# A change to a kernel

A Trainium2 kernel in raw Bass. Each change is traced through the code before it is run; then its result is given, and at the end why.

## The inputs

From the reference program:

~~~python
D_MODEL = 1024
BATCH = 1
SEQ = 256
DEPTH = 2
HEAD_DIM = 64
NSA_HEADS = 4
DIFF_HEADS = 4
FOX_HEADS = 8
NSA_WIDTH = NSA_HEADS * HEAD_DIM
DIFF_WIDTH = DIFF_HEADS * HEAD_DIM
FOX_WIDTH = FOX_HEADS * HEAD_DIM
MIX_WIDTH = NSA_WIDTH + DIFF_WIDTH + FOX_WIDTH
NSA_KV_HEADS = 1
NSA_GROUP = NSA_HEADS // NSA_KV_HEADS
NSA_BRANCHES = 3
CMP_BLOCK = 32
CMP_STRIDE = 16
CMP_HIDDEN = 256
SLC_BLOCK = 64
SLC_TOPK = 16
WINDOW = 512
DIFF_QK_DIM = HEAD_DIM // 2
DIFF_V_DIM = HEAD_DIM
D_FF = 2752
PLE_DIM = 256
ROPE_THETA = 10000.0
QUERY_BLOCK = 128
SLC_QUERY_BLOCK = 32
LN_EPS = 1e-5
NEG_BIG = -1e30
DEEPNORM_ALPHA = (2.0 * DEPTH) ** 0.25
DEEPNORM_BETA = (8.0 * DEPTH) ** -0.25
IN_SPLITS = (
    NSA_WIDTH,
    6 * NSA_KV_HEADS * HEAD_DIM,
    NSA_BRANCHES * NSA_HEADS,
    2 * DIFF_HEADS * DIFF_QK_DIM,
    2 * DIFF_HEADS * DIFF_QK_DIM,
    DIFF_HEADS * DIFF_V_DIM,
    FOX_WIDTH, FOX_WIDTH, FOX_WIDTH,
    FOX_HEADS,
)
IN_COLS = sum(IN_SPLITS)
N_MOD = 9
def setup_inputs(seed=0):
    out = dict(first_inputs(seed))
    for name, value in second_inputs(seed + 1).items():
        if name != "x":
            out[name + "_2"] = value
    return out
def setup_inputs(seed=0):
    import zlib
    import numpy as np
    out = dict(_drawn_inputs(seed))
    spreads = {}
    factors = {'fox_b_f': 51.448,
     'nsa_pos_k': 200.0,
     'nsa_pos_v': 200.0,
     'nsa_phi_k1': 28.798,
     'nsa_phi_k2': 28.361,
     'diff_lambda': 5.678,
     'diff_subln_g': 176.418,
     'ple_b_gate': 22.853,
     'conv_pw1_b_2': 8.0,
     'conv_dw_b_2': 6.09,
     'conv_ln_g_2': 3.005,
     'conv_ln_b_2': 8.0,
     'conv_pw2_b_2': 5.129,
     'attn_sink_2': 8.0,
     'nsa_phi_v1': 3.256,
     'nsa_phi_v2': 2.95}
    for name, (base, spread) in spreads.items():
        noise = np.random.default_rng([zlib.crc32(name.encode()), seed]).standard_normal(out[name].shape)
        drawn = base * np.exp(spread * noise) if base else spread * noise
        out[name] = __import__('jax').numpy.asarray(drawn.astype(out[name].dtype))
    for name, factor in factors.items():
        out[name] = (out[name] * factor).astype(out[name].dtype)
    return out
~~~

## The kernel

This version passes the check below. Parts that the changes do not touch are left out, as marked.

~~~python
import math
from contextlib import ExitStack
import numpy as np
import concourse.bass as bass
from concourse import mybir
P = 128
D = 1024
KT = D // P
S = 256
ST = S // P
DEPTH = 2
FF = 2816
FT = FF // P
Q = 512
RING = 11
STEPS = 11
LOOPS = FT // STEPS
AHEAD = 8
GROUPS = 18
NEG = -1e30
ALPHA = (2.0 * DEPTH) ** 0.25
CMP_BLOCK, CMP_STRIDE = 32, 16
# ... lines 23 to 30 stand in the diff
PITCH = 32
F32 = mybir.dt.float32
F32R = mybir.dt.float32r
# ... lines 34 to 49 left out
    at, place = 0, {}
# ... lines 51 to 57 left out
    def put(name, a, rows=slice(0, P)):
# ... lines 59 to 87 left out
    seen = (ends[None, None, :] <= np.arange(S).reshape(ST, P).T[:, :, None])
# ... lines 89 to 115 left out
def by_k(w):
    return w.reshape(-1, P, w.shape[1]).transpose(1, 0, 2)
def stream():
# ... lines 119 to 128 left out
    fills = [("ada", l, g, 8, True) for l in range(DEPTH) for g in range(GROUPS)][::-1]
    for l in range(DEPTH):
# ... lines 131 to 133 left out
        yield from (("tile", ("w_in", l), t, 2, t == T_FORGET) for t in range(2, 18))
        yield from (("values", ("w_v", l), t, 4, False) for t in range(3))
        yield ("tile", ("w_v", l), 6, 2, False)
# ... lines 137 to 143 stand in the diff
        yield fills.pop()
        yield ("ple_proj", l, 0, 4, True)
        yield ("tile", ("ple", l), 0, 8, False)
        yield from (("tile", ("ple", l), t, 2, False) for t in range(4, KT))
# ... lines 148 to 161 stand in the diff
            yield from tiles(("pw2", 0), KT)
            yield fills.pop()
        else:
            yield ("tile", ("qk", 0), 0, 4, False)
            yield from (("tile", ("qk", 0), t, 2, False) for t in range(2, 10))
# ... lines 167 to 172 stand in the diff
def raw_quarters():
    return [raw for _, _, _, n, raw in stream() for _ in range(n)]
def lay_weights(inp):
    def matrix(key):
        kind, l = key
        if kind == "w_in":
# ... lines 179 to 182 left out
            last = np.zeros((D, P), np.float32)
# ... lines 184 to 201 left out
    def gate_up(key):
        kind, l = key
        if kind in ("ffn1", "ffn2"):
            out = []
            for n in ("gate", "up"):
                w = np.zeros((D, FF), np.float32)
                a = inp[f"{kind}_w_{n}"][l]
                w[:, :a.shape[1]] = a
                out.append(w)
            return out
        w = inp["conv_pw1_w_2"][0] if kind == "conv" else inp[f"{kind[:4]}_wi_2"][l]
        h = w.shape[1] // 2
        return [w[:, :h], w[:, h:]]
    def down(key):
        kind, l = key
        if kind in ("ffn1", "ffn2"):
# ... lines 218 to 225 left out
    at = 0
    held = {}
    def once(what, key, make):
        if held.get(what, (None,))[0] != key:
            held[what] = (key, make())
        return held[what][1]
    for kind, key, t, n, _ in items:
# ... lines 233 to 238 stand in the diff
        elif kind == "tile":
            w = once("tile", key, lambda: by_k(matrix(key)))
            parts = [w[:, 4 * a:4 * a + 4, i * P:i * P + P].reshape(P, -1) for a in range(2) for i in range(t, t + n // 2)]
        elif kind == "values":
            parts = [once("values", key, lambda: by_k(matrix(key)))[:, :, 2 * t * P:2 * t * P + 2 * P].reshape(P, -1)]
        elif kind == "ada":
            parts = [once("ada", key, lambda: by_k(inp["ada_w_2"][key]))[:, :, t * Q:t * Q + Q].reshape(P, -1)]
        elif kind == "phi":
            parts = [np.concatenate([inp[m][key].reshape(CMP_BLOCK, 64, HID).transpose(1, 0, 2)
                                     for m in ("nsa_phi_k1", "nsa_phi_v1")], axis=0).reshape(P, -1)]
        elif kind == "phi2":
            k2, v2 = by_k(inp["nsa_phi_k2"][key]), by_k(inp["nsa_phi_v2"][key])
            parts = [np.concatenate([k2, k2], axis=2).reshape(P, -1), np.zeros((P, Q - 2 * P), np.float32), v2.reshape(P, -1)]
        else:
            parts = [by_k(inp["ple_w_proj"][key]).reshape(P, -1)]
# ... lines 254 to 264 left out
        self.at = {}
    def __call__(self, sem, n=1):
        self.at[sem.name] = self.at.get(sem.name, 0) + n
        return self.at[sem.name]
    def now(self, sem):
        return self.at.get(sem.name, 0)
def build(nc, weights, consts, x_in, ctx_in, p_in, out, n_quarters):
    place, width = columns()
    RAW = raw_quarters()
    FILLS = DEPTH * GROUPS
    with ExitStack() as stack:
# ... lines 276 to 279 left out
        ps = stack.enter_context(nc.psum_tensor("ps", [P, 8, 512], F32))
        raw = sb("raw", [P, RING, Q])
        high = sb("high", [P, RING, Q])
        low = sb("low", [P, RING, Q])
# ... lines 284 to 290 left out
        gated = sb("gated", [P, 2, 512])
        std = sb("std", [P, 512])
        row_buf = sb("row_buf", [P, Q])
        mods_raw = sb("mods_raw", [P, NMOD, KT, 2])
# ... lines 295 to 336 left out
        tmp = gated
        square = hidden
        wide = hidden[:, KT:2 * KT, :]
# ... lines 340 to 345 stand in the diff
        def c(name, rows=slice(0, P)):
            s, w = place[name]
            return cst[rows, s:s + w]
        def r(ap):
            return ap.bitcast(F32R)
        landed = [sem(f"quarter_landed{i}") for i in range(RING)]
# ... lines 352 to 354 left out
        quarter_done = sem("quarter_done")
        high_ready = sem("high_ready")
        low_ready = sem("low_ready")
# ... lines 358 to 370 left out
        sig_ready = sem("sig_ready")
# ... lines 372 to 378 left out
        conv_taken = sem("conv_taken")
        side_product = sem("side_product")
        side_added = sem("side_added")
# ... lines 382 to 428 left out
        rows_taken = sem("rows_taken")
        rows_turned = sem("rows_turned")
        cols_taken = sem("cols_taken")
# ... lines 432 to 460 left out
            e.finish()
# ... lines 462 to 468 stand in the diff
            return ps[:, 4 + b, :].rearrange("p (t s) -> p t s", t=2)
        def halves(T):
# ... lines 471 to 500 left out
        JOBS = mixer_jobs()
# ... lines 502 to 534 left out
        class PE:
# ... lines 536 to 547 left out
            def mm(self, out, lhsT, rhs, first, last, **kw):
                return nc.tensor.matmul(out, lhsT, rhs, start=first, stop=last, **kw)
# ... lines 550 to 555 left out
            def quarter(self, lap=None):
                q, lo = self.q, self.split + 1
                assert not RAW[q]
                self.pe.wait_ge(low_ready, lo if lap is None else lap * (4 * STEPS) + lo)
# ... lines 560 to 562 left out
            def raw_quarter(self):
                q = self.q
                assert RAW[q]
                self.pe.wait_ge(landed[q % RING], 16 * (q // RING + 1))
                self.q += 1
# ... lines 568 to 575 stand in the diff
                        for n, (o, first) in enumerate(outs):
                            if i == 0:
                                quarters.append(self.quarter(lap))
                            if coming and n == 0:
                                self.pe.wait_ge(in_ready, coming[k])
                            h, lo = quarters[n]
                            w = (h[:, i * P:i * P + P], lo[:, i * P:i * P + P])
                            m = self.mm3(o, w, self.z(k, slice(0, T)), first and k == 0, k == KT - 1, skip_group_check=True)
                            if i == 3:
                                self.done(m)
            def tile(self, o, T, lap=None, coming=None):
                self.group([(o, True)], T, lap, coming)
            def gate_up(self, j, T):
                if T == 512:
                    return [(ps[:, 2 * (j % 4) + g, :], True) for g in range(2)]
                return [(ps[:, j % 4, g * S:g * S + S], g == 0) for g in range(2)]
# ... lines 592 to 648 left out
            def stats(self, T, bank, ready, per, src):
                for k in range(KT):
                    if k % 2 == 0:
                        self.pe.wait_ge(ready, self.seen(ready, per))
                    m = self.mm(ps[:, bank, 0:T], c("mean"), src[:, k, 0:T], k == 0, k == KT - 1)
                m.then_inc(stat_ready, 1)
            def turn_rows(self, bank):
                if self.turns == self.fills:
                    return
                if self.turns:
                    self.pe.wait_ge(cols_taken, self.turns)
                self.turns += 1
                self.pe.wait_ge(rows_taken, self.turns)
                for i in range(4):
                    m = self.mm(ps[:, bank, 2 * i:2 * i + 2], row_buf[:, i * P:i * P + P], c("row_sel"), True, True)
                m.then_inc(rows_turned, 1)
            def fill(self, rows=4, cols=6):
                self.turn_rows(cols)
                if self.fills == 0:
                    self.pe.wait_ge(cs_ready, 1)
                for k in range(KT):
                    w = self.raw_quarter()
                    strip = slice(32 * (k % 4), 32 * (k % 4) + 32)
                    self.done(self.mm(ps[strip, rows, :], cs[:, k, :], w, k < 4, k >= 4))
                self.fills += 1
            def fills_out(self):
                if self.fills:
                    self.pe.wait_ge(rows_taken, self.fills)
                if self.turns:
                    self.pe.wait_ge(cols_taken, self.turns)
# ... lines 679 to 684 left out
            def pre_norm(self, T, n, l):
# ... lines 686 to 691 stand in the diff
                    for k in (6, 7):
                        self.stat(T, 0, sq_ready, square, k, False)
                if self.turns < fills_before(l, n):
                    self.turn_rows(3)
                assert self.turns >= fills_before(l, n)
            def ple(self, l):
# ... lines 698 to 706 left out
                coming = self.coming_input(S)
                self.fills_out()
                self.group([(ps[:, d, 0:S], True) for d in range(4)], S, coming=coming)
                for d in range(4, KT):
                    self.pe.wait_ge(sig_ready, self.seen.now(sig_ready) + d - 3)
# ... lines 712 to 716 left out
            def mixer(self, l):
# ... lines 718 to 783 left out
                self.mm(ps[:, 4, 0:NC], c("swap64"), kc[:], True, True).then_inc(kc_swapped, 1)
                pe.wait_ge(kc_ready, seen(kc_ready, 2))
                pe.wait_ge(val_ready, seen(val_ready, 1))
                for t in range(ST):
                    for h in (0, 2, 1, 3):
                        q = slice(64 * (h % 2), 64 * (h % 2) + 64)
# ... lines 790 to 801 stand in the diff
                m.then_inc(cmp_out, 1)
                pe.wait_ge(forget_low, seen(forget_low, 2))
# ... lines 804 to 810 stand in the diff
                    pair = (first, first + 1)
                    t = JOBS[first][0]
                    kw = (t + 1) * P
                    own = slice(t * P, t * P + P)
                    for m in range(2):
                        for n, (a, b) in enumerate(((zh, zh), (zl, zh), (zh, zl))):
                            for j in pair:
                                qt, kt, p0, wd, _, _ = JOBS[j][1][m]
                                rows = slice(p0, p0 + wd)
                                self.mm(ps[:, score_bank(j), m * S:m * S + kw], r(halves_at(a, qt)[rows, 0, own]), r(halves_at(b, kt)[rows, 0, 0:kw]),
                                        m == 0 and n == 0, False, skip_group_check=True)
                    for j in pair:
                        for m in range(2):
                            p0, wd, _, fh = JOBS[j][1][m][2:]
                            rows = slice(p0, p0 + wd)
# ... lines 826 to 828 left out
                    for j in pair:
                        both = ps[:, score_bank(j), :].rearrange("p (m k) -> p m k", m=2)[:, :, t * P:kw]
                        self.mm(both, r(ident_r[:]), r(low_r[:].unsqueeze(1).broadcast_to([P, 2, P])), False, True,
                                skip_group_check=True).then_inc(score_ready, 1)
                def blocks(j):
# ... lines 834 to 840 stand in the diff
                    h, lo = self.quarter()
                    for t in rows:
# ... lines 843 to 889 left out
            def conv(self):
                pe, seen = self.pe, self.seen
                coming = self.coming_input(512)
# ... lines 893 to 900 stand in the diff
                self.fill(6, 7)
                self.stats(512, 1, sq_ready, 1, square)
                self.fill(6, 7)
                coming = self.coming_input(S)
                self.fills_out()
                self.square_product(512, coming)
            def attention(self):
                pe, seen = self.pe, self.seen
                self.fills_out()
# ... lines 910 to 912 left out
                pe.wait_ge(in_ready, seen.now(in_ready))
# ... lines 914 to 928 left out
                for n in range(4):
                    self.mm(ps[:, n, :], c("swapax"), q_at[:, 2 * n:2 * n + 2, :], True, True).then_inc(swapped, 1)
                self.mm(ps[:, 4, :], c("swapax"), k_at[:, :, 0:S], True, True).then_inc(swapped, 1)
# ... lines 932 to 937 left out
                def scores(first):
                    pair = (first, first + 1)
                    for n, (a, b) in enumerate(((zh, zh), (zl, zh), (zh, zl))):
                        for j in pair:
                            t, p, g, i = JOBS2[j]
                            rows = slice(64 * i, 64 * i + 64)
# ... lines 944 to 946 left out
                    for j in pair:
                        t = JOBS2[j][0]
                        self.mm(ps[:, score_bank(j), P:2 * P] if t == 0 else ps[:, score_bank(j), 0:P], r(ident_r[:]), r((low_r if t == 0 else high_r)[:]),
                                False, True, skip_group_check=True).then_inc(score_ready, 1)
                def v_of(j, kb, v):
# ... lines 952 to 958 stand in the diff
                    self.stat(S, 0, sq_ready, square, k, False)
        @block.tensor
        def _(pe):
            stages(PE(pe))
        class Act:
# ... lines 964 to 971 left out
            def f(self, out, in_, func, **kw):
                return nc.scalar.activation(out, in_, func, **kw)
            def start(self):
                self.act.wait_ge(x_landed, 16)
            def high(self, lap=None):
                q, act = self.s, self.act
                self.s += 1
                if q >= len(RAW) or RAW[q]:
                    return
                self.n += 1
                at = 16 * (q // RING + 1)
                act.wait_ge(landed[q % RING], at if lap is None else lap * (16 * 4) + at)
                at = q - RING + 1 + RING
                act.wait_ge(quarter_done, at if lap is None else lap * (4 * STEPS) + at)
                self.f(r(high[:, q % RING, :]), raw[:, q % RING, :], ACT.Copy).then_inc(high_ready, 1)
            def ahead(self, n=0):
                while self.s < self.q + n + AHEAD:
                    self.high()
            def used(self, n):
                self.ahead(n)
                self.q += n
                self.act.wait_ge(quarter_done, self.q + RING)
# ... lines 994 to 1035 left out
            def take_rows(self):
                if self.taken == self.fills:
                    return
                self.act.wait_ge(quarter_done, self.rows_at + RING)
                if self.taken:
                    self.act.wait_ge(rows_turned, self.taken)
                self.taken += 1
                self.f(row_buf[:], ps[:, self.rows_bank, :], ACT.Copy).then_inc(rows_taken, 1)
            def fill(self, rows=4, cols=6):
                self.take_rows()
                self.q += KT
                self.rows_at, self.rows_bank = self.q, rows
                self.fills += 1
# ... lines 1049 to 1108 left out
            def mixer(self, l):
# ... lines 1110 to 1126 left out
                self.f(fl[:, 1, :], fl[:, 1, :], ACT.Ln, bias=c("eps", slice(0, 8))[:, 3:4]).then_inc(forget_act, 1)
# ... lines 1128 to 1146 left out
                self.f(kc[:], ps[:, 3, 0:NC], ACT.Copy).then_inc(kc_raw, 1)
                self.q += 1
# ... lines 1149 to 1161 stand in the diff
                        self.f(probs[:, b, m * S:m * S + (t + 1) * P], ps[:, score_bank(j), m * S:m * S + (t + 1) * P], ACT.Exp,
                               bias=neg_max[:, j, m:m + 1], accum_out=sums[:, j, m:m + 1]).then_inc(exp_done, 1)
# ... lines 1164 to 1169 stand in the diff
                self.ahead(4)
                for n in range(4, 16, 4):
                    self.act.wait_ge(quarter_done, self.q + n + RING)
# ... lines 1173 to 1183 left out
            def turn_heads(self):
                act, seen = self.act, self.seen
                for t in range(ST):
                    for b in range(2):
                        act.wait_ge(heads_turned, seen(heads_turned))
                        self.f(r(zh[:, 4 * b:4 * b + 4, t * P:t * P + P]), ps[:, 2 * t + b, :].rearrange("p (k q) -> p k q", k=4),
# ... lines 1190 to 1219 stand in the diff
                    act.wait_ge(dev_ready, seen(dev_ready))
                    self.f(square[:, k:k + 2, :], conv_out[:, k:k + 2, :], ACT.Square).then_inc(sq_ready, 1)
                self.take_rows()
                act.wait_ge(stat_ready, seen(stat_ready, 2))
                self.f(std[:], ps[:, 1, :], ACT.Sqrt, bias=c("eps")[:, 2:3]).then_inc(std_ready, 1)
                self.fill(6, 7)
                for k in range(KT):
                    act.wait_ge(scaled_ready, seen(scaled_ready))
                    self.f(conv_out[:, k, :], conv_out[:, k, :], ACT.Silu, bias=c("conv_ln_b")[:, k:k + 1]).then_inc(act_step, 1)
# ... lines 1229 to 1232 left out
            def attention(self):
# ... lines 1234 to 1256 left out
                def exps(j, b):
                    self.f(probs[:, b, :], ps[:, score_bank(j), :], ACT.Exp, bias=neg_max[:, j, 0:1], accum_out=sums[:, j, 0:1]).then_inc(exp_done, 1)
# ... lines 1259 to 1265 stand in the diff
                act, seen = self.act, self.seen
                for k in range(KT):
# ... lines 1268 to 1270 left out
                self.f(std[:, 0:S], ps[:, 0, 0:S], ACT.Sqrt, bias=c("eps")[:, 2:3]).then_inc(std_ready, 1)
        @block.scalar
        def _(act):
            stages(Act(act))
        class Dve:
# ... lines 1276 to 1283 left out
            def start(self):
                v = self.dve
                nc.vector.memset(gated[:, :, :], 0.0).then_inc(hidden_ready, RING)
                nc.vector.memset(forget_r[:], 0.0).then_inc(forget_cleared, 1)
                nc.vector.memset(row_buf[:, :], 0.0).then_inc(quarter_done, RING)
# ... lines 1289 to 1296 left out
            def low(self, lap=None):
                q = self.s
                self.s += 1
                if q >= len(RAW) or RAW[q]:
                    return
                self.n += 1
                self.dve.wait_ge(high_ready, self.n if lap is None else lap * (4 * STEPS) + self.n)
                self.tt(r(low[:, q % RING, :]), raw[:, q % RING, :], high[:, q % RING, :], ALU.subtract).then_inc(low_ready, 1)
            def ahead(self, n=0):
                while self.s < self.q + n + AHEAD:
                    self.low()
            def used(self, n):
                self.ahead(n)
                self.q += n
                self.dve.wait_ge(quarter_done, self.q + RING)
            def tt(self, out, a, b, op):
                return nc.vector.tensor_tensor(out, a, b, op)
            def stt(self, out, a, s, b, op0, op1):
                return nc.vector.scalar_tensor_tensor(out, a, s, b, op0, op1)
# ... lines 1316 to 1325 left out
            def ffn(self, T, rms=False):
# ... lines 1327 to 1331 left out
                with v.Fori(0, LOOPS) as i:
                    for j in range(STEPS):
# ... lines 1334 to 1337 left out
                        self.tt(h[:, i, j, 0:T], gated[:, j % 2, 0:T], up, ALU.mult).then_inc(hidden_ready, 1)
# ... lines 1339 to 1352 left out
            def y_wait(self, T, d):
                if self.by_tile:
                    self.used(2 if T == 512 else 4)
                elif d % 4 == 3:
                    self.dve.wait_ge(quarter_done, self.q - (2 if d == 3 else 0) + RING)
                else:
                    self.dve.wait_ge(y_ready, self.seen(y_ready))
            def take_cols(self, bank):
                if self.taken == self.fills:
                    return
                g = self.taken % GROUPS
                self.taken += 1
                self.dve.wait_ge(rows_turned, self.taken)
                nc.vector.tensor_copy(mods_raw[:].rearrange("p a k c -> p (a k c)")[:, 8 * g:8 * g + 8], ps[:, bank, 0:8]).then_inc(cols_taken, 1)
                if g % 2 == 1:
                    self.dve.wait_ge(cols_taken, self.taken)
# ... lines 1369 to 1374 stand in the diff
                b = c(f"ada_b{l}")[:, at * KT:at * KT + KT].unsqueeze(2).broadcast_to([P, KT, 2])
                i = self.tt(mods[:, at], mods_raw[:, at], b, ALU.add)
# ... lines 1377 to 1384 left out
            def post_norm(self, scale, eps, g, b):
                v, seen = self.dve, self.seen
                for n in range(4):
                    self.y_wait(S, 2 * n + 1)
                    self.stt(wide[:, 2 * n:2 * n + 2, 0:S], x[:, 2 * n:2 * n + 2, 0:S], scale, y_bank(n), ALU.mult, ALU.add).then_inc(z_ready, 1)
# ... lines 1390 to 1400 left out
                for m in range(KT + 2):
                    if m < KT:
                        self.stt(x[:, m, 0:S], wide[:, m, 0:S], g[:, m:m + 1], rstd[:, 0:S], ALU.mult, ALU.mult).then_inc(scaled_ready, 1)
# ... lines 1404 to 1459 left out
            def mixer(self, l):
# ... lines 1461 to 1512 left out
                self.tt(kc[:], kc[:], kc_t[:], ALU.add).then_inc(kc_ready, 1)
                v.wait_ge(cmp_scores, seen(cmp_scores))
                add = c("cmp_add").rearrange("p (t c) -> p t c", t=ST).unsqueeze(2).broadcast_to([P, ST, 2, NC])
# ... lines 1516 to 1524 left out
                for t in range(ST):
# ... lines 1526 to 1536 stand in the diff
                                cmp_s[:, 4 * t:4 * t + 4].unsqueeze(2).broadcast_to([P, 4, 64]), ALU.mult)
# ... lines 1538 to 1543 left out
                def take(j, b):
                    t, maps, kind, at = JOBS[j]
# ... lines 1546 to 1556 left out
                    if kind in ("fox", "diff0"):
                        self.tt(dst, src, cf, ALU.mult).then_inc(out_taken, 1)
                    else:
                        half = tmp[:, 0, 0:P].rearrange("p (m d) -> p m d", m=2)
                        self.tt(half, src, cf, ALU.mult).then_inc(out_taken, 1)
# ... lines 1562 to 1572 left out
                nc.vector.tensor_reduce(rms[:].rearrange("p (t h) -> p t h", t=ST), sq, AX.X, ALU.add).then_inc(rms_in, 1)
                v.wait_ge(rms_act, seen(rms_act))
                self.link(nc.vector.reciprocal(rms[:], rms[:]))
                for t in range(ST):
# ... lines 1577 to 1582 stand in the diff
                v, seen = self.dve, self.seen
                for t in range(ST):
                    for b in range(2):
                        v.wait_ge(heads_ready, seen(heads_ready))
                        rows = slice(t * P, t * P + P)
                        self.tt(r(zl[:, 4 * b:4 * b + 4, rows]), ps[:, 2 * t + b, :].rearrange("p (k q) -> p k q", k=4),
                                zh[:, 4 * b:4 * b + 4, rows], ALU.subtract).then_inc(in_ready, 1)
# ... lines 1590 to 1606 left out
            def residual(self, T, g):
# ... lines 1608 to 1610 left out
                for k, h, cols in pieces(T):
                    if h == 0 and (T == 512 or k % 2 == 0):
                        self.y_wait(T, k if T == 512 else k + 1)
                    self.stt(x[:, k, cols], y_tile(T, k)[:, cols], mods[:, g, k, h:h + 1], x[:, k, cols], ALU.mult, ALU.add).then_inc(res_ready, 1)
                v.wait_ge(res_ready, seen(res_ready, KT * T // S))
            def conv(self):
# ... lines 1617 to 1622 left out
                def gate(n):
                    v.wait_ge(sig_ready, seen(sig_ready))
# ... lines 1625 to 1653 stand in the diff
                for k in range(0, KT, 2):
                    self.tt(conv_out[:, k:k + 2, :], conv_out[:, k:k + 2, :], ps[:, 0, :].unsqueeze(1).broadcast_to([P, 2, 512]), ALU.subtract).then_inc(dev_ready, 1)
                self.fill(6, 7)
                v.wait_ge(dev_ready, seen(dev_ready, 4))
                seen(stat_ready)
                v.wait_ge(std_ready, seen(std_ready))
                self.link(nc.vector.reciprocal(rstd[:], std[:]))
                for k in range(KT):
                    self.stt(conv_out[:, k, :], conv_out[:, k, :], c("conv_ln_g")[:, k:k + 1], rstd[:], ALU.mult, ALU.mult).then_inc(scaled_ready, 1)
                self.fill(6, 7)
                for k in range(KT):
                    v.wait_ge(norm_ready, seen(norm_ready))
                    self.tt(r(zl[:, k, :]), conv_out[:, k, :], zh[:, k, :], ALU.subtract).then_inc(in_ready, 1)
                self.ahead()
                self.link(self.tt(cmp_s[:], c("pw2_b"), mods[:, 5, :, 0], ALU.mult))
# ... lines 1669 to 1673 left out
            def low_by_pool(self, n):
                for q in range(self.q, self.q + n):
                    assert not RAW[q] and q >= self.s - n
                    if q >= self.s:
                        self.n += 1
                self.s = max(self.s, self.q + n)
            def attention(self):
# ... lines 1681 to 1696 left out
                def maxima(j, b):
# ... lines 1698 to 1700 left out
                    self.ts(neg_max[:, j, 0:1], coef[:, j, 0:1], c("sink")[:, h:h + 1], -1.0, ALU.max, ALU.mult).then_inc(max_ready, 1)
                def copy(j, b):
                    nc.vector.tensor_copy(probs_t[:, b, :], ps[:, 3 + b, :]).then_inc(probs_t_ready, 1)
                def take(j, b):
# ... lines 1705 to 1709 left out
                    v.wait_ge(out_ready, seen(out_ready))
# ... lines 1711 to 1716 stand in the diff
                v, seen = self.dve, self.seen
# ... lines 1718 to 1723 left out
        def _(dve):
            stages(Dve(dve))
        @block.gpsimd
        def _(pool):
            pool.dma_start(ple_p[:], p_in).then_inc(rest_landed, 16)
            pool.dma_start(x[:, :, S:512], ctx_in).then_inc(rest_landed, 16)
            first = 0
            for kind, key, _, n, _ in stream():
# ... lines 1732 to 1749 stand in the diff
                    if t == 0:
# ... lines 1751 to 1758 stand in the diff
            pool.wait_ge(stored, 16)
# ... lines 1760 to 1779 left out
~~~

## The check

Each version is built for the chip and then run in the instruction-level simulator with its race detector on. The run must end, and the outputs must be finite and agree with the reference within bounds. A version can fail by a data race, a semaphore race, a deadlock, NaN or inf, wrong values, a read of memory that it has not written, or a refusal by the build. The simulator fills memory that was never written with NaN and refuses most reads of bytes that still belong to an earlier tile. The race detector takes semaphore waits and drains, with what follows from them, as order. Queue order serves between TensorE's matmuls and transposes, except in the row-tile case below; on another engine it does not order a compute instruction's write after an earlier compute instruction's read, whatever the distance. It also counts as data races, when nothing orders them, two engines on one PSUM bank and 32-partition quadrant, reads included; two matmuls from different row tiles of one tiling mode into one bank and quadrant; and two Pool instructions in which different Q7 cores both read or both write the same 16 partitions, the cores being counted from each operand's start partition. A wait on an engine's compute instruction covers its earlier compute instructions. Most reads of SBUF or PSUM bytes last written under another tensor's name are refused, padding included.

## Change 1, to the kernel above

~~~diff
--- before.py
+++ after.py
@@ -23,8 +23,7 @@
 NC = (S - CMP_BLOCK) // CMP_STRIDE + 1
 HID = 256
 TAPS = 31
-SIDE = 9
-CONV_FILLS = (2,) * 8
+SIDES = (0, 7, 9, 9, 9, 9, 9, 13)
 LATE_FILLS = 3
 PAD = (TAPS - 1) // 2
 NMOD = 9
@@ -137,7 +136,6 @@
         yield ("phi", l, 0, 16, True)
         yield ("phi2", l, 0, 2, True)
         yield fills.pop()
-        yield fills.pop()
         yield from tiles(("w_out", l), KT)
         yield fills.pop()
         yield from ffn(("ffn2", l))
@@ -148,14 +146,13 @@
         if l == DEPTH - 1:
             yield fills.pop()
     for l in range(DEPTH):
-        if l > 0:
-            yield fills.pop()
+        yield fills.pop()
         yield from ffn(("ffn1_2", l))
         yield fills.pop()
         if l == 0:
             for t in range(KT):
-                yield ("up", ("conv", 0), t, 4, False)
-                for _ in range(CONV_FILLS[t]):
+                for a in range(2):
+                    yield ("up_half", ("conv", 0), (t, a), 2, False)
                     yield fills.pop()
             yield fills.pop()
             yield fills.pop()
@@ -167,6 +164,7 @@
             yield ("values", ("v", 0), 0, 4, False)
             for _ in range(LATE_FILLS):
                 yield fills.pop()
+            yield fills.pop()
             yield from tiles(("wo", 0), KT)
         yield from ffn(("ffn2_2", l))
     assert not fills
@@ -233,6 +231,10 @@
         if kind == "up":
             g, u = once("up", key, lambda: [by_k(w) for w in gate_up(key)])
             parts = [w[:, 4 * a:4 * a + 4, i * P:i * P + P].reshape(P, -1) for a in range(2) for i in range(t, t + n // 4) for w in (g, u)]
+        elif kind == "up_half":
+            g, u = once("up", key, lambda: [by_k(w) for w in gate_up(key)])
+            i, a = t
+            parts = [w[:, 4 * a:4 * a + 4, i * P:i * P + P].reshape(P, -1) for w in (g, u)]
         elif kind == "down":
             w = once("down", key, lambda: by_k(down(key)))
             parts = [w[:, i, a * Q:a * Q + Q] for a in range(2) for i in range(t, t + n // 2)]
@@ -340,6 +342,7 @@
         conv_in = carve(0, KT, 2, S + 2 * PAD)
         conv_out = carve(KT * 2 * (S + 2 * PAD), KT, 512)
         side = carve(KT * 2 * (S + 2 * PAD) + KT * 512, 4, 512)
+        side_before = [sum(SIDES[:n]) for n in range(KT)]
         q_at = carve(0, KT, S)
         k_at = carve(2048, 2, 512)
         v_at = carve(3072, 4, 256)
@@ -462,7 +465,7 @@
         def fills_before(l, n):
             return GROUPS * l + 6 * n + (4 if (n, l) != (2, 1) else 6)
         def has_fill(n, l):
-            return (n, l) not in ((0, 0), (2, 1))
+            return (n, l) != (2, 1)
         def y_tile(T, d):
             return ps[:, d, :] if T == 512 else ps[:, 4 + d // 2, d % 2 * S:d % 2 * S + S]
         def y_bank(b):
@@ -568,8 +571,8 @@
                 return raw[:, q % RING, :]
             def done(self, mm):
                 mm.then_inc(quarter_done, 1)
-            def group(self, outs, T, lap=None, coming=None):
-                for a in range(2):
+            def group(self, outs, T, lap=None, coming=None, halves=(0, 1)):
+                for a in halves:
                     quarters = []
                     for i in range(4):
                         k = 4 * a + i
@@ -686,6 +689,7 @@
                 if (n, l) == (0, 0):
                     for k in range(KT):
                         self.stat(T, 0, sq_ready, square, k, False)
+                    self.fill(1, 2)
                 else:
                     if has_fill(n, l):
                         self.fill(1, 2)
@@ -790,12 +794,10 @@
                         at = (2 * t + h // 2) * 16
                         m = self.mm(ps[:, 5 + h % 2, at:at + NC], proj[q, T_NQ + h // 2, t * P:t * P + P], kc[q, :], True, True)
                 m.then_inc(cmp_scores, 1)
-                self.fill(0, 1)
                 pe.wait_ge(cmp_probs, seen(cmp_probs))
                 for t in range(ST):
                     m = nc.tensor.transpose(ps[:, 7, t * P:t * P + P], sc[:, t, :, :].rearrange("p a b -> p (a b)"), c("ident"))
                 m.then_inc(cmp_turned, 1)
-                self.fill(4, 3)
                 pe.wait_ge(cmp_t, seen(cmp_t))
                 for t in range(ST):
                     m = self.mm(ps[:, 7, t * 256:t * 256 + 256], pc_t[:, t, :], vc_diag[:], True, True)
@@ -804,7 +806,6 @@
                 pe.wait_ge(qk_low, seen(qk_low, 8))
                 if l == 0:
                     pe.wait_ge(masks_ready, 3)
-                self.fills_out()
                 def scores(first):
                     if first == 2:
                         pe.wait_ge(cmp_taken, l + 1)
@@ -834,7 +835,9 @@
                     t, maps, _, _ = JOBS[j]
                     return [(m, kb, m * S + kb * P, v) for m, (_, _, _, _, v, _) in enumerate(maps) for kb in range(t + 1)]
                 self.jobs(len(JOBS), 2, scores, blocks, lambda j, kb, v: val[:, kb, v:v + 64], lambda j: JOBS[j][0] + 1)
+                self.fill(7, 4)
                 self.turn_heads()
+                self.fills_out()
                 self.square_product(S, rms=False)
             def values(self, o, rows):
                 for a in range(4):
@@ -893,8 +896,8 @@
                 for n in range(KT):
                     if n >= 2:
                         pe.wait_ge(conv_taken, seen.now(conv_taken) + n - 1)
-                    self.group([(ps[:, 2 * (n % 2) + g, :], True) for g in range(2)], 512, coming=coming if n == 0 else None)
-                    for _ in range(CONV_FILLS[n]):
+                    for a in range(2):
+                        self.group([(ps[:, 2 * (n % 2) + g, :], True) for g in range(2)], 512, coming=coming if n == 0 else None, halves=(a,))
                         self.fill(6, 7)
                 seen(conv_taken, KT)
                 self.stats(512, 0, z_ready, 2, conv_out)
@@ -952,7 +955,9 @@
                     t, p, g, i = JOBS2[j]
                     return v_at[:, kb, 64 * (2 * p + i):64 * (2 * p + i) + 64]
                 self.jobs(len(JOBS2), 1, scores, lambda j: [(0, kb, kb * P, None) for kb in range(4)], v_of, lambda j: 4)
+                self.fill(7, 4)
                 self.turn_heads()
+                self.fills_out()
                 self.square_product(S)
             def finish(self):
                 for k in (6, 7):
@@ -1149,13 +1154,10 @@
                 act.wait_ge(cmp_in, seen(cmp_in))
                 self.f(sc[:].rearrange("p t h c -> p (t h) c")[:, :, 0:NC], sc[:].rearrange("p t h c -> p (t h) c")[:, :, 0:NC],
                        ACT.Exp).then_inc(cmp_exp, 1)
-                self.fill(0, 1)
                 act.wait_ge(cmp_turned, seen(cmp_turned))
                 self.f(pc_t.rearrange("p t q -> p (t q)"), ps[:, 7, 0:S], ACT.Copy).then_inc(cmp_t, 1)
-                self.take_rows()
-                self.fill(4, 3)
-                self.ahead()
-                self.take_rows()
+                self.fill(7, 4)
+                self.ahead(-5)
                 def exps(j, b):
                     t, maps, _, _ = JOBS[j]
                     for m in range(2):
@@ -1164,6 +1166,7 @@
                 self.jobs(len(JOBS), exps)
                 act.wait_ge(rms_in, seen(rms_in))
                 self.f(rms[:], rms[:], ACT.Sqrt, bias=c("eps")[:, 1:2], scale=1.0 / 64).then_inc(rms_act, 1)
+                self.take_rows()
                 self.turn_heads()
                 self.last_product()
             def last_product(self):
@@ -1190,30 +1193,50 @@
                                ACT.Copy).then_inc(heads_ready, 1)
             def residual(self, T, g):
                 pass
+            def next_high(self):
+                while RAW[self.s]:
+                    self.s += 1
+                self.high()
+            def gate_of(self, n):
+                self.act.wait_ge(quarter_done, self.q + RING)
+                if n >= 2:
+                    self.act.wait_ge(conv_taken, self.seen.now(conv_taken) + n - 1)
+                self.f(gated[:, n % 2, :], ps[:, 2 * (n % 2) + 1, :], ACT.Sigmoid,
+                       bias=c("pw1_b")[:, KT + n:KT + n + 1]).then_inc(sig_ready, 1)
             def conv(self):
                 act, seen = self.act, self.seen
-                for n in range(KT):
-                    self.ahead(4)
-                    self.take_rows()
-                    self.used(4)
-                    if n >= 2:
-                        act.wait_ge(conv_taken, seen.now(conv_taken) + n - 1)
-                    self.f(gated[:, n % 2, :], ps[:, 2 * (n % 2) + 1, :], ACT.Sigmoid,
-                           bias=c("pw1_b")[:, KT + n:KT + n + 1]).then_inc(sig_ready, 1)
-                    for _ in range(CONV_FILLS[n]):
-                        self.fill(6, 7)
-                    if n == 0:
-                        continue
+                w = c("conv_w").rearrange("p (k t) -> p k t", k=KT)
+                for n in range(2):
+                    while self.s < self.q + 2:
+                        self.next_high()
+                    self.q += 2
+                    self.fill(6, 7)
+                    self.next_high()
+                    self.next_high()
+                    self.q += 2
+                    self.gate_of(n)
+                    self.fill(6, 7)
+                for n in range(1, KT):
                     act.wait_ge(conv_taken, seen.now(conv_taken) + n + 1)
-                    w = c("conv_w").rearrange("p (k t) -> p k t", k=KT)
-                    for t in range(SIDE):
-                        at = SIDE * (n - 1) + t
+                    for t in range(SIDES[n]):
+                        at = side_before[n] + t
                         if at >= 4:
                             act.wait_ge(side_added, at - 3)
                         self.f(side[:, at % 4, :].rearrange("p (a s) -> p a s", a=2), conv_in[:, n, :, t:t + S], ACT.Copy,
                                scale=w[:, n, t:t + 1]).then_inc(side_product, 1)
-                        if t < 4 and n < KT - 1:
-                            self.ahead(t + 1 - AHEAD)
+                        if n == KT - 1:
+                            continue
+                        if t in (0, 1, 3, 4):
+                            self.next_high()
+                        if t == 2:
+                            self.q += 2
+                            self.fill(6, 7)
+                        if t == 5:
+                            self.take_rows()
+                            self.q += 2
+                        if t == 6:
+                            self.gate_of(n + 1)
+                            self.fill(6, 7)
                 seen(conv_taken, KT)
                 self.fill(6, 7)
                 for k in range(0, KT, 2):
@@ -1259,7 +1282,9 @@
                     t, p, g, i = JOBS2[j]
                     h = 4 * (2 * p + i) + g
                     self.f(sink_e[:, j:j + 1], c("sink")[:, h:h + 1], ACT.Exp, bias=neg_max[:, j, 0:1]).then_inc(sink_ready, 1)
+                self.fill(7, 4)
                 self.jobs(len(JOBS2), exps)
+                self.take_rows()
                 self.turn_heads()
                 self.by_tile = True
             def finish(self):
@@ -1369,6 +1394,9 @@
                     self.modulation((self.taken - 1) // GROUPS, g // 2)
             def fill(self, rows=4, cols=6):
                 self.take_cols(cols)
+                self.q += KT
+                self.fills += 1
+            def filled(self):
                 self.q += KT
                 self.fills += 1
             def modulation(self, l, at):
@@ -1526,11 +1554,10 @@
                     mul = c("cmp_mul")[:, t * NC:t * NC + NC].unsqueeze(1).broadcast_to([P, 4, NC])
                     i = self.tt(sc[:, t, :, 0:NC], sc[:, t, :, 0:NC], mul, ALU.mult)
                 i.then_inc(cmp_probs, 1)
-                self.fill(0, 1)
                 g = gates[:].rearrange("p t (h b) -> p t h b", h=4)
                 self.link(self.tt(cmp_s[:].rearrange("p (t h) -> p t h", t=ST), cmp_m[:].rearrange("p (t h) -> p t h", t=ST), g[:, :, :, 0], ALU.mult))
-                self.fill(4, 3)
-                self.ahead()
+                while self.s < self.q + KT + 3:
+                    self.low()
                 v.wait_ge(cmp_out, seen(cmp_out))
                 for t in range(ST):
                     i = self.tt(heads[:, t, 0:256].rearrange("p (h d) -> p h d", h=4), ps[:, 7, t * 256:t * 256 + 256].rearrange("p (h d) -> p h d", h=4),
@@ -1577,6 +1604,7 @@
                     self.link(self.tt(od[:, t], od[:, t], rms[:, 4 * t:4 * t + 4].unsqueeze(2).broadcast_to([P, 4, 64]), ALU.mult))
                     i = self.tt(od[:, t], od[:, t], subg[:].unsqueeze(1).broadcast_to([P, 4, 64]), ALU.mult)
                 i.then_inc(heads_whole, 1)
+                self.fill(7, 4)
                 self.turn_heads()
                 self.last_product()
             def turn_heads(self):
@@ -1625,29 +1653,42 @@
                     self.stt(conv_in[:, n, :, PAD:PAD + S], ps[:, 2 * (n % 2), :].rearrange("p (a s) -> p a s", a=2), c("pw1_b")[:, n:n + 1],
                              gated[:, n % 2, :].rearrange("p (a s) -> p a s", a=2), ALU.add, ALU.mult).then_inc(conv_taken, 1)
                     v.wait_ge(conv_taken, seen(conv_taken))
-                self.used(4)
+                def next_gate(n):
+                    self.low_by_pool(2)
+                    self.q += 2
+                    self.filled()
+                    self.low_by_pool(2)
+                    self.q += 2
+                    v.wait_ge(quarter_done, self.q + RING)
+                    gate(n)
+                    self.filled()
+                self.used(2)
+                self.fill(6, 7)
+                self.used(2)
                 gate(0)
+                self.filled()
                 for n in range(KT):
-                    for _ in range(CONV_FILLS[n]):
-                        self.fill(6, 7)
-                    if n < KT - 1:
-                        self.low_by_pool(4)
-                        self.q += 4
-                        v.wait_ge(quarter_done, self.q + RING)
-                        gate(n + 1)
+                    if 0 < n < KT - 1:
+                        next_gate(n + 1)
                     acc = ps[:, 4 + n % 2, :].rearrange("p (a s) -> p a s", a=2)
                     part = conv_out[:, n, :].rearrange("p (a s) -> p a s", a=2)
+                    first = SIDES[n]
                     if n == 0:
                         self.link(self.ts(acc, conv_in[:, n, :, 0:S], w[:, n, 0:1], c("conv_b")[:, n:n + 1], ALU.mult, ALU.add))
+                        first = 1
                     else:
-                        v.wait_ge(side_added, SIDE * n)
-                    for t in range(SIDE if n else 1, TAPS):
+                        v.wait_ge(side_added, side_before[n] + SIDES[n])
+                    for t in range(first, TAPS):
                         last = t == TAPS - 1
-                        i = self.stt(part if last else acc, conv_in[:, n, :, t:t + S], w[:, n, t:t + 1], part if n and t == SIDE else acc, ALU.mult, ALU.add)
+                        i = self.stt(part if last else acc, conv_in[:, n, :, t:t + S], w[:, n, t:t + 1], part if n and t == first else acc, ALU.mult, ALU.add)
                         if last:
                             i.then_inc(z_ready, 1)
                         else:
                             self.link(i)
+                        if n == 0 and t == PAD - 1:
+                            next_gate(1)
+                        if t in ((3, PAD - 1, 18, 27), (first + 2, first + 14))[n > 0] and n < KT - 1 and (n, t) != (KT - 2, first + 14):
+                            self.take_cols(7)
                 v.wait_ge(low_ready, self.n)
                 v.wait_ge(z_ready, seen(z_ready, KT))
                 v.wait_ge(stat_ready, seen(stat_ready))
@@ -1711,6 +1752,7 @@
                     self.ts(heads[:, t, 64 * h:64 * h + 64], ps[:, 5 + b, 0:64], coef[:, j, 1:2], None, ALU.mult).then_inc(out_taken, 1)
                 self.jobs(len(JOBS2), maxima, copy, take)
                 self.ts(rms[:, 0:1], coef[:, 0, 0:1], 1.0, None, ALU.mult).then_inc(heads_whole, 1)
+                self.fill(7, 4)
                 self.turn_heads()
                 self.last_product()
             def finish(self):
@@ -1732,18 +1774,18 @@
                 if key == ("conv", 0):
                     break
                 first += n
-            starts = [first + 4 * n + KT * sum(CONV_FILLS[:n]) for n in range(KT)]
+            starts = [first + (2 + KT) * h for h in range(2 * KT)]
             def low_of(n, i):
-                q = starts[n] + i
+                q = starts[2 * n + i // 2] + i % 2
                 pool.wait_ge(high_ready, sum(not a for a in RAW[:q + 1]))
                 nc.gpsimd.tensor_tensor(r(low[:, q % RING, :]), raw[:, q % RING, :], high[:, q % RING, :], ALU.subtract).then_inc(low_ready, 1)
-            pool.wait_ge(low_ready, sum(not a for a in RAW[:starts[1]]))
+            pool.wait_ge(low_ready, sum(not a for a in RAW[:starts[2]]))
             for i in range(4):
                 low_of(1, i)
             for n in range(1, KT):
                 part = conv_out[:, n, :]
-                for t in range(SIDE):
-                    at = SIDE * (n - 1) + t
+                for t in range(SIDES[n]):
+                    at = side_before[n] + t
                     pool.wait_ge(side_product, at + 1)
                     if at:
                         pool.wait_ge(side_added, at)
@@ -1751,8 +1793,8 @@
                         nc.gpsimd.tensor_scalar(part, side[:, at % 4, :], c("conv_b")[:, n:n + 1], None, ALU.add).then_inc(side_added, 1)
                     else:
                         nc.gpsimd.tensor_tensor(part, part, side[:, at % 4, :], ALU.add).then_inc(side_added, 1)
-                    if t < 4 and n < KT - 1:
-                        low_of(n + 1, t)
+                    if t in (0, 1, 3, 4) and n < KT - 1:
+                        low_of(n + 1, (0, 1, None, 2, 3)[t])
             pool.wait_ge(result_ready, 1)
             pool.wait_ge(rest_landed, 32)
             pool.dma_start(out, wide[:, :, 0:S]).then_inc(stored, 16)
~~~

### Trace

1. Hunks in order.
   - Constants: `SIDES` replaces `SIDE` and `CONV_FILLS`.
   - `stream()`: one pop fewer per mixer, one more before `ffn1_2` at l=0, `up_half` items with a fill after each half, and one pop before `wo`.
   - `lay_weights`: `up_half`.
   - `side_before`; `has_fill` now true for (0,0).
   - PE: `group(halves=)`, `fill(1,2)` in `pre_norm` (0,0), and mixer fills on banks 0/1 and 4/3 replaced by one `fill(7, 4)` after the jobs. The conv fills per half. Attention gains `fill(7, 4)`.
   - Act: matching fills, `next_high`, `gate_of`, a new conv interleave.
   - DVE: `filled`, `next_gate`, `take_cols(7)` between taps.
   - Pool: new `starts`, `SIDES`, and lows at t in (0,1,3,4).

2. Does the fill count still reach 36? The changes are -2 (mixers), +1 (l=0), +1 (before `wo`), and conv 16 to 16, so the net is 0. `assert not fills` holds if it held before.

3. Is modulation ready in time? The printed pops, with a total of 36, leave 7 + 2 = 9 fills before the second block. Then (0,0) makes 10. `fills_before(0,1)` = 10, and the `fill(1,2)` at (1,0) first turns the tenth, so turns = 10 and the assert holds. Conv brings 27, two more make 29, and (2,0) makes 30. Layer 1 has 31, 32, three late (35) and the new one (36). At (2,1) the bound is 18+12+6 = 36, with turns 35, so `turn_rows(3)` makes 36. Could layer 1 overwrite `mods[:, 5]` too early? That needs fill index 29, made in `pre_norm(2,0)`, after the conv residual. The old schedule was one fill further on here, so this has slack.

4. `up_half` layout: each half is gate, up, each [128, 4*128] = 512 columns. `group` with `halves=(a,)` takes two quarters at i=0 and issues k=4a..4a+3. Start is only at k=0 and stop only at k=7. The fills between write bank 6 (rows) and bank 7 (turns), while the open groups sit in banks 0-3. `has_written` clears per bank, so the open sums survive.

5. Mixer ring limits. Let W be the first `w_out` quarter and W-8..W-1 the fill. Act runs `fill` (q = W), then `ahead(-5)`: s < W+3. The high of W+2 waits for W-8 finished quarters, which is phi2's end. Quarter W+3 would need the fill's first quarter, which PE runs after the jobs, so the bound stops in the right place. DVE has q = W-8 and loops to `q + KT + 3` = W+3, the same set.

6. Mixer handshake. PE `fill(7,4)` turns the previous fill and waits for its `rows_taken`. Act has taken those rows before its jobs. DVE waits on `rows_turned` only after `heads_whole`. Act's `take_rows` after `rms_act` waits for the eight fill matmuls, which precede PE's `turn_heads`. No cycle. Banks: `turn_heads` uses 0-3, and `square_product` (4-7) follows `fills_out`, which waits for both the row read of 7 and the column read of 4.

7. Removed `fills_out` before the scores: it guarded banks 0, 1, 4 and 3 of the removed fills. Is an older fill's row bank still unread? The fill before the mixer is followed by 18 input tiles and values. The bank protection there lies in lines left out, so no fault can be rested on it.

8. Bank 7 and 4 after the jobs: DVE's copy of a transpose out of 4 (attention prints `ps[:, 3 + b, :]`) precedes `probs_t_ready`, on which the output matmuls depend. Score reads by Act end at `exp_done`, before the transposes. In the mixer bank 7's `cmp_out` is freed by `cmp_taken`. The attention outputs use 5 and 6. The score bank function is left out; any choice is released through the same chain.

9. Conv start, with q relative. Act: quarters 0,1 high; takes the previous rows; highs 10,11 (slots freed by 0,1). `gate_of(0)` waits for 12. Had s already been 8, `next_high` skips raw quarters to 10. DVE: `used(2)` reaches s = 10, `fill` takes the old columns, then `used(2)` reaches s = 20. `low_by_pool(2)` at q = 20: 20 >= 20-2; s = 22; next at q = 30. The asserts hold.

10. First trips of fill F0..F15. F_h starts after half h, needing rows of F_{h-1} and columns of F_{h-2}. F1 needs rows of F0: Act's fill after `gate_of(0)`. DVE takes F0 at t=3. `next_gate(1)` at t=14 waits for half 3, so F2 must run: rows F1 are taken by Act between highs 20,21 and 30,31, columns F0 at t=3. Good. F3 needs columns F1, taken at t=14 after the gate. At t=18 F2 is turned by F3. At t=27 F3 must be turned by F4, which needs half 4: Act n=1 t=0,1 highs, Pool `low_of(2, 0/1)`, rows F3 at t=2, columns F2 at t=18. It proceeds.

11. Middle trip. Act n=2, t=5 waits for F6, which needs rows F5 (Act n=2, t=2) and columns F4 (DVE n=1, t=9). DVE n=1 at t=21 takes F5, turned when F6 starts. Act n=2 itself needs conv_taken for gate 2, which DVE did before those taps. F7 needs rows F6 (t=5) and columns F5. `gate_of(3)` needs only half 7, before F7. No circular wait.

12. Last trips. DVE n=5 takes F12, F13; n=6 takes F14 at first+2 and skips F15. F15 is turned by the fill after the first statistics; Act's `fill(6, 7)` after n=7 has taken its rows, and DVE's fill takes the columns. The counts match.

13. Side work: `side_before` = 0,0,7,16,25,34,43,52; total 65. Act reuses slot at%4 after `side_added` at-3. Pool waits for the product at+1 and its prior add. At n=1, t=4 Act needs add 1, which precedes any low needing Act's later highs. DVE waits for `side_before[n] + SIDES[n]` before reading `part` at t=first. For n=0 `first = 1`, and `acc` was initialised. Every tap 0..30 occurs once.

14. Low ownership: `starts = first + 10h` matches the stream. Pool waits for all DVE lows before `starts[2]`, so `low_ready` has one ordered incrementer at a time. DVE later waits for `self.n`. Each low waits for a high that waited for its slot.

15. Gate banks: `gate_of(n)` reads bank 2(n%2)+1 after both halves; PE rewrites it only after the `conv_taken` for n. Its `gated` slot waits for the gate two earlier.

16. (0,0): statistics use bank 0, the fill 1, the turn 2. The Act and DVE calls guarded by `has_fill` are left out; the name is shared, and Act's prior-row waits do not depend on the new matmuls.

17. Weighing: no fault is found. The riskiest access is the mixer's late fill on banks 7 and 4, closed by `fills_out` before `square_product`; the riskiest wait is DVE's `take_cols(7)` at t=27, closed by Act's n=1 side loop. The forecast is a pass, with residual doubt in the unseen `pre_norm` and attention lines.

Verdict before the run: it passes the check (chance of passing: 73 in 100).

### Result

The version passed the check. It also gave the right result on a Trainium2 chip.

## Why change 1 passed

A near version failed with a data race:

~~~text
PsumBankConflict: PSUM bank conflict (core 0): PE WRITE(ps) and the earlier DVE READ(ps) both use PSUM bank 7, partitions 0-31, and nothing orders them: the earlier instruction is DVE instruction #1737 and engine PE is only synchronized with DVE instructions through #1735.
Prior Instruction I-28958 : DVE TensorCopy wait:S[rows_turned]>=12 out=[dt.float32@mods_raw_set+88:[[144, 128], [1, 8]]] in=[dt.float32@ps_set+3608:[[4096, 128], [1, 8]]]  update:S[cols_taken]++1
[cut]
~~~

From that version to this one (the hunks that bear on the fault; 2 others are left out):

~~~diff
--- before.py
+++ after.py
@@ -26,5 +26,4 @@
 SIDES = (0, 7, 9, 9, 9, 9, 9, 13)
 LATE_FILLS = 3
-COLS = 4
 PAD = (TAPS - 1) // 2
 NMOD = 9
@@ -657,17 +656,16 @@
                     m = self.mm(ps[:, bank, 0:T], c("mean"), src[:, k, 0:T], k == 0, k == KT - 1)
                 m.then_inc(stat_ready, 1)
-            def turn_rows(self, bank, places=1):
+            def turn_rows(self, bank):
                 if self.turns == self.fills:
                     return
-                if self.turns >= places:
-                    self.pe.wait_ge(cols_taken, self.turns - places + 1)
-                at = 8 * (self.turns % places)
+                if self.turns:
+                    self.pe.wait_ge(cols_taken, self.turns)
                 self.turns += 1
                 self.pe.wait_ge(rows_taken, self.turns)
                 for i in range(4):
-                    m = self.mm(ps[:, bank, at + 2 * i:at + 2 * i + 2], row_buf[:, i * P:i * P + P], c("row_sel"), True, True)
+                    m = self.mm(ps[:, bank, 2 * i:2 * i + 2], row_buf[:, i * P:i * P + P], c("row_sel"), True, True)
                 m.then_inc(rows_turned, 1)
-            def fill(self, rows=4, cols=6, places=1):
-                self.turn_rows(cols, places)
+            def fill(self, rows=4, cols=6):
+                self.turn_rows(cols)
                 if self.fills == 0:
                     self.pe.wait_ge(cs_ready, 1)
@@ -901,10 +899,10 @@
                     for a in range(2):
                         self.group([(ps[:, 2 * (n % 2) + g, :], True) for g in range(2)], 512, coming=coming if n == 0 else None, halves=(a,))
-                        self.fill(6, 7, COLS)
+                        self.fill(6, 7)
                 seen(conv_taken, KT)
                 self.stats(512, 0, z_ready, 2, conv_out)
-                self.fill(6, 7, COLS)
+                self.fill(6, 7)
                 self.stats(512, 1, sq_ready, 1, square)
-                self.fill(6, 7, COLS)
+                self.fill(6, 7)
                 coming = self.coming_input(S)
                 self.fills_out()
@@ -1385,17 +1383,19 @@
                 else:
                     self.dve.wait_ge(y_ready, self.seen(y_ready))
-            def take_cols(self, bank, places=1):
+            def take_cols(self, bank):
                 if self.taken == self.fills:
                     return
                 g = self.taken % GROUPS
-                at = 8 * (self.taken % places)
                 self.taken += 1
                 self.dve.wait_ge(rows_turned, self.taken)
-                nc.vector.tensor_copy(mods_raw[:].rearrange("p a k c -> p (a k c)")[:, 8 * g:8 * g + 8], ps[:, bank, at:at + 8]).then_inc(cols_taken, 1)
+                nc.vector.tensor_copy(mods_raw[:].rearrange("p a k c -> p (a k c)")[:, 8 * g:8 * g + 8], ps[:, bank, 0:8]).then_inc(cols_taken, 1)
                 if g % 2 == 1:
                     self.dve.wait_ge(cols_taken, self.taken)
                     self.modulation((self.taken - 1) // GROUPS, g // 2)
-            def fill(self, rows=4, cols=6, places=1):
-                self.take_cols(cols, places)
+            def fill(self, rows=4, cols=6):
+                self.take_cols(cols)
+                self.q += KT
+                self.fills += 1
+            def filled(self):
                 self.q += KT
                 self.fills += 1
@@ -1657,15 +1657,16 @@
                     self.low_by_pool(2)
                     self.q += 2
-                    self.fill(6, 7, COLS)
+                    self.filled()
                     self.low_by_pool(2)
                     self.q += 2
                     v.wait_ge(quarter_done, self.q + RING)
                     gate(n)
+                    self.filled()
                 self.used(2)
-                self.fill(6, 7, COLS)
+                self.fill(6, 7)
                 self.used(2)
                 gate(0)
+                self.filled()
                 for n in range(KT):
-                    self.fill(6, 7, COLS)
                     if 0 < n < KT - 1:
                         next_gate(n + 1)
@@ -1687,4 +1688,6 @@
                         if n == 0 and t == PAD - 1:
                             next_gate(1)
+                        if t in ((3, PAD - 1, 18, 27), (first + 2, first + 14))[n > 0] and n < KT - 1 and (n, t) != (KT - 2, first + 14):
+                            self.take_cols(7)
                 v.wait_ge(low_ready, self.n)
                 v.wait_ge(z_ready, seen(z_ready, KT))
~~~

The likeliest break is the column bank of the conv fills. PE turns a fill's rows into bank 7 while DVE copies the previous fill's columns out of the same bank. The simulator's rule, also in the Trainium skill's PSUM page, goes by bank and 32-partition quadrant. Disjoint columns therefore do not help.

`turn_rows` keeps this version right: once `self.turns` is nonzero it waits for `cols_taken` to reach `self.turns`, so every earlier copy has finished before the next matmul writes.

The near version kept four places of eight columns and waited only for `self.turns - places + 1`. Its message names the DVE copy that waits for `rows_turned` 12. That copy reads `ps` at 3608 = 7 × 512 + 24, place 3 of bank 7. The PE writer is likely the next turn: with `turns` at 12 it goes to place 0 and waits only for 9 copies, where this version waits for 12.

The stricter wait needs timely copies. DVE makes them with `self.take_cols(7)` between taps, at 3, 14, 18 and 27 of block 0. The one at 14 follows `next_gate(1)`, so PE has already passed the turn that it awaits. No run of the single-place wait with the near version's DVE placement is shown.

The trace in hindsight. The forecast was right. Step 10 decided it: fill h needs "columns of F_{h-2}", with each take traced to its turn. It used that wait for progress and never stated that it also keeps PE and DVE apart in bank 7, and step 17 ranked another access first.

Step 9 is false in "highs 10,11 (slots freed by 0,1)". With `RING` 11 they reuse the slots of relative quarters -1 and 0; the waits still hold.

Steps 7 and 16 rested on left-out lines. Step 8's "any choice is released through the same chain" was a guess, since `score_bank` is not printed, and the nine early fills in step 3 are partly unseen. The pass settles these doubts for the checker; the chip run gave the right result.

To carry over. When a change moves or multiplies hand-over slots inside one PSUM bank, check that the writer waits for every earlier read of that bank and quadrant, not just of its own columns, and that the reader's new position can still be reached.
